# A change to a kernel

A Trainium2 kernel in raw Bass. Each change is traced through the code before it is run; then its result is given, and at the end why.

## The inputs

From the reference program:

~~~python
D_MODEL = 2048
BATCH = 1
SEQ = 512
DEPTH = 1
DEC_BATCH = 8
DEC_SEQ = 8
PAST_LEN = 2048
PAGE_SIZE = 128
ATT_HEADS = 16
ATT_HEAD_DIM = 64
D_ATT = ATT_HEADS * ATT_HEAD_DIM
Q_BLOCK = 128
D_SSM = D_MODEL
SSM_HEAD_DIM = 64
SSM_HEADS = D_SSM // SSM_HEAD_DIM
SSM_GROUPS = 8
SSM_STATE = 128
CONV_WIDTH = 4
CONV_DIM = D_SSM + 2 * SSM_GROUPS * SSM_STATE
SSD_CHUNK = 128
PEER_HEADS = 8
N_KEYS = 128
N_EXPERTS = N_KEYS * N_KEYS
PK_DIM = 256
PK_HALF = PK_DIM // 2
PK_TOPK = 16
PEER_BLOCK = 128
IN_SIZES = (D_ATT, D_ATT, D_ATT, ATT_HEADS, D_SSM, CONV_DIM, SSM_HEADS, D_MODEL, D_MODEL)
N_IN = 3 * D_ATT + ATT_HEADS + D_SSM + CONV_DIM + SSM_HEADS + 2 * D_MODEL
DEEPNORM_ALPHA = (2 * DEPTH) ** 0.25
DEEPNORM_BETA = (8 * DEPTH) ** -0.25
NORM_EPS = 1e-5
CACHE_FORGET_BIAS = 7.0
kernel_name = 'fox_mamba2_peer_hybrid_step'
~~~

The reference program's inputs, by name, type and shape:

~~~text
x_prompt: float32 [1, 512, 2048]
x_sample: float32 [8, 8, 2048]
cache_k: float32 [1, 160, 128, 16, 64]
cache_v: float32 [1, 160, 128, 16, 64]
cache_logf: float32 [1, 160, 128, 16]
state_ssm: float32 [1, 8, 32, 64, 128]
state_conv: float32 [1, 8, 3, 4096]
page_table: int32 [8, 16]
w_in: float32 [1, 2048, 13360]
b_fgate: float32 [1, 16]
conv_w: float32 [1, 4, 4096]
conv_b: float32 [1, 4096]
dt_bias: float32 [1, 32]
a_log: float32 [1, 32]
d_skip: float32 [1, 32]
ssm_norm_w: float32 [1, 2048]
w_br_att: float32 [1, 1024, 2048]
w_br_ssm: float32 [1, 2048, 2048]
w_out: float32 [1, 2048, 2048]
ln1_g: float32 [1, 2048]
ln1_b: float32 [1, 2048]
w_query: float32 [1, 2048, 2048]
sub_keys: float32 [1, 8, 2, 128, 128]
expert_u: float32 [1, 16384, 2048]
expert_v: float32 [1, 16384, 2048]
ln2_g: float32 [1, 2048]
ln2_b: float32 [1, 2048]
~~~

## The kernel

This version passes the check below. Parts that the changes do not touch are left out, as marked.

~~~python
from contextlib import ExitStack
import concourse.bass as bass
from concourse import mybir
F32 = mybir.dt.float32
F32R = mybir.dt.float32r
I32 = mybir.dt.int32
U32 = mybir.dt.uint32
ALU = mybir.AluOpType
ACT = mybir.ActivationFunctionType
AX = mybir.AxisListType.X
ds = bass.ds
P = 128
D = 2048
KT = D // P
TP, NB, TB = 512, 8, 8
TS = NB * TB
T = TP + TS
HALF = T // 2
AH, DH = 16, 64
DA = AH * DH
SH, SG, SR, SN = 32, 8, 4, 128
PAGES, PAGE = 16, 128
PH, NK, TOPK = 8, 128, 16
PICKS = PH * TOPK
ALPHA = 2.0 ** 0.25
# ... lines 26 to 32 stand in the diff
    def __init__(self, nc, ctx):
        self.nc, self.whole = nc, ctx
        self.ctx, self.sems = ExitStack(), []
    def pool_sem(self, name):
        return self.whole.enter_context(self.nc.semaphore(name))
    def sem(self, name):
        self.sems.append(self.ctx.enter_context(self.nc.semaphore(name)))
        return self.sems[-1]
    def run(self, stage, *args):
        self.last_ctx, self.last_sems = self.ctx, self.sems
        self.ctx, self.sems, self.held = ExitStack(), [], {}
        stage(self.nc, self, *args)
        self.last_ctx.close()
    def clear_last(self, pool):
        for s in self.last_sems:
            pool.sem_clear(s)
# ... lines 49 to 55 left out
    def hold(self, eng, name):
        if name not in self.held:
            self.held[name] = self.sem("held_" + name)
        eng.sem_inc(self.held[name], 1)
# ... lines 60 to 66 stand in the diff
    FIRST = 17
    SLOTS = 20
# ... lines 69 to 71 left out
    ROUNDS = (NT - FIRST) // SLOTS
# ... lines 73 to 78 stand in the diff
        xl = sb("a_xl", [P, KT, T], F32R)
        w = sb("a_w", [P, RING, KT * P])
# ... lines 81 to 88 left out
        w_in = [tl.sem(f"a_w_in{s}") for s in range(RING)]
        wh_out = tl.sem("a_wh_out")
        w_split = tl.sem("a_w_split")
        item_done = tl.sem("a_item_done")
        copied_a = tl.sem("a_copied_a")
        copied_v = tl.sem("a_copied_v")
        flight = tl.pool_sem("a_flight")
        stored = [tl.sem(f"a_stored{s}") for s in range(RING)]
# ... lines 97 to 99 left out
        spare = vout.rearrange("p b i n -> p (b i n)")
        m = sb("b_m", [64, T])
        e, u, l, c, cum, reset = [spare[0:64, i * T:(i + 1) * T] for i in range(6)]
        wf, ncum = e, u[0:AH, :]
        fac = spare[0:96, 6 * T:7 * T]
        facg = spare[:, 7 * T:7 * T + SG * 60].rearrange("p (g a q r) -> p g a q r", g=SG, a=5, q=3)
# ... lines 106 to 120 left out
        g_stored = tl.sem("b_stored")
# ... lines 122 to 127 left out
        sm = sb("d_sm", [P, 2, 4])
# ... lines 129 to 134 stand in the diff
        q_out = tl.sem("d_q_out")
# ... lines 136 to 147 left out
        stage = [flat(out[:, :, :]), flat(vout[:, 0, :, :]), flat(vout[:, 1, :, :]), flat(w[:, 2:4, :])]
        quarter = lambda x, q: x[:, 4 * q:4 * q + 4, :].rearrange("p k n -> p (k n)")
        def rounds(eng, body):
            for t in range(SLOTS):
                body(0, t)
            with eng.Fori(1, ROUNDS) as r:
                for t in range(SLOTS):
                    body(r, t)
        with nc.Block() as block:
            @block.sync
            def _(sp):
# ... lines 159 to 179 left out
                for k in range(2):
                    sp.dma_start(qa[DH + 1:DH + 2, k, :], io["ones_row"][:, 0:TP]).then_inc(d_const, 16)
# ... lines 182 to 195 stand in the diff
                    pe.wait_ge(w_split, it + 1)
                    if type(tau) is not int or tau >= 2:
                        pe.wait_ge(copied_a, tau - 1)
# ... lines 199 to 252 left out
                def body(r, t):
                    product(SLOTS * r + FIRST + t, SLOTS * r + FIRST + V_ITEMS + t, (FIRST + t) % 2, (FIRST + V_ITEMS + t) % 2)
                    s = step_of(t)
                    if s is not None:
                        scores(r, s)
                        if type(r) is not int or s >= 1:
                            turn(*back(r, s, 1))
                        if type(r) is not int or s >= 2:
                            values(*back(r, s, 2))
# ... lines 262 to 280 left out
            def _(act):
# ... lines 282 to 346 left out
                def copy_turned(r, s):
                    b = s % QB
                    n = (b + 1) * P
                    act.wait_ge(t_out, STEPS * r + s + 1)
# ... lines 351 to 356 stand in the diff
                    if s is not None and (type(r) is not int or r > 0 or s >= 1):
                        exps(*back(r, s, 1))
                    if not (last and t == SLOTS - 1):
                        split_late(*((r, t + 1) if t + 1 < SLOTS else (r + 1, 0)))
                    if s is not None and (type(r) is not int or r > 0 or s >= 2):
                        copy_turned(*back(r, s, 2))
                    if t % 5 == 3 and not (last and t == SLOTS - 2):
                        k = t // 5 + 1
# ... lines 365 to 370 stand in the diff
                    split_x(q)
# ... lines 372 to 399 left out
            def _(dve):
# ... lines 401 to 485 left out
                def output(h, k):
                    dve.wait_ge(pv_out, QB * h + QB)
# ... lines 488 to 493 stand in the diff
                    first = type(r) is int and r == 0
                    if s is not None and not (first and s == 0):
                        maximum(*back(r, s, 1))
                    if t % 5 == 0:
                        scale(4 * r + t // 5, t // 5, r)
                    if not (last and t == SLOTS - 1):
                        it = FIRST + V_ITEMS + t + 1
                        split(it, SLOTS * r + it + 1)
                    if s is not None and not (first and s == 0):
                        normalize(*back(r, s, 1))
# ... lines 504 to 509 stand in the diff
                split(1, 2)
                evict(0)
                dve.wait_ge(copied_a, 1)
# ... lines 513 to 520 left out
# ... lines 521 to 530 stand in the diff
                for t in range(SLOTS):
                    body(ROUNDS - 1, t, True)
# ... lines 533 to 536 left out
            def _(pool):
                def store(tau, r=0):
                    late = tau >= FIRST
                    pool.wait_ge(copied_a, SLOTS * r + tau + 1)
# ... lines 541 to 554 stand in the diff
                    tl.hold(pool, "a_pool")
# ... lines 556 to 565 stand in the diff
                        pool.wait_ge((v_copied_a, v_copied_v)[i % 2], (3, 2)[i % 2] * b + i // 2 + 1)
                        pool.dma_start(dr["v_tok"][t0 + skip:t0 + P, b * 512:b * 512 + 512], vout[skip:P, b, i, :]
# ... lines 568 to 583 stand in the diff
        pb = lambda n, s: ctx.enter_context(nc.psum_tensor(n, s, F32))
        ident = sb("c_ident", [P, P])
        mask_p = sb("c_mask_p", [P, P])
# ... lines 587 to 603 stand in the diff
        bmask = sb("c_bmask", [P, NB, P])
# ... lines 605 to 610 left out
        mo = sb("c_mo", [P, 2, T])
        ms = sb("c_ms", [P, T])
# ... lines 613 to 618 left out
# ... lines 619 to 632 stand in the diff
# ... lines 633 to 640 left out
        sel = sb("e_sel", [P, NB, HQ])
        maskn = sb("e_maskn", [P, TB])
# ... lines 643 to 653 stand in the diff
# ... lines 654 to 665 left out
# ... lines 666 to 685 stand in the diff
# ... lines 686 to 698 left out
        att_st = tl.sem("e_att_st")
# ... lines 700 to 713 stand in the diff
                        sp.dma_start(csb[:, g % 2, i, :], row.to_broadcast([P, T])).then_inc(loaded[g % 2], 16)
                def load_group(g):
                    k = g % 2
# ... lines 717 to 723 stand in the diff
                    sp.dma_start(kn[:, b % 2, :, :], dr["uT"][K0:K0 + 8, :, t0:t0 + TB].rearrange("a p n -> p a n")).then_inc(q_in[b % 2], 16)
                    sp.dma_start(ncn[:, b % 2, :], dr["ncum"][:, t0:t0 + TB]).then_inc(q_in[b % 2], 16)
# ... lines 726 to 732 stand in the diff
                sp.dma_start(tf[:, :, :], dr["facg"].rearrange("g p n -> p g n")).then_inc(const_in, 16)
# ... lines 734 to 739 left out
# ... lines 740 to 762 stand in the diff
# ... lines 763 to 765 left out
                    sp.dma_start(dr["attT"][:, :, TP + TB * g:TP + TB * g + TB].rearrange("a p n -> p a n"), oT[:, :, :]).then_inc(att_st, 16)
                    sp.wait_ge(group_done, g + 1)
# ... lines 768 to 781 stand in the diff
                        pool.wait_ge(k_used, n - RK + 1)
                    pool.indirect_dma_start(kr[:, n % RK, :], None, io["cache_k"],
                                            bass.IndirectOffsetOnAxis(ik[:, n:n + 1], axis=0)).then_inc(k_in[n % RK], 16)
                def page_v(b, c):
                    n = PAGES * b + c
                    if n >= RV:
# ... lines 788 to 800 stand in the diff
# ... lines 801 to 808 left out
# ... lines 809 to 838 stand in the diff
# ... lines 839 to 843 left out
                def before_matrix(g, c):
                    t0, n = CH[c]
# ... lines 846 to 867 left out
                def after_matrix(g, c):
                    t0, n = CH[c]
                    k, ck = g % 2, 5 * g + c
                    xc = xc2[:, k, :, :]
                    dve.wait_ge(y_out, ck + 1)
                    if c > 0:
                        v.tensor_tensor(t2[:, :, 0:n], p_o[:, :, 0:n], csj[:, k, :, t0:t0 + n], ALU.mult)
                        dve.drain()
# ... lines 876 to 882 stand in the diff
                            dve.wait_ge(h_st, 16 * (g - 1))
# ... lines 884 to 912 left out
                def normed(g):
                    dve.wait_ge(root_out, g + 1)
# ... lines 915 to 921 stand in the diff
                    if b:
                        dve.wait_ge(s_out, 4 * b)
# ... lines 924 to 934 stand in the diff
# ... lines 935 to 950 left out
                def outputs(b):
# ... lines 952 to 959 left out
# ... lines 960 to 983 stand in the diff
                    segments(g, 0)
# ... lines 985 to 992 stand in the diff
# ... lines 993 to 996 left out
# ... lines 997 to 1004 stand in the diff
# ... lines 1005 to 1011 left out
# ... lines 1012 to 1039 stand in the diff
                    k = g % 2
# ... lines 1041 to 1046 left out
                def decay(g, c):
# ... lines 1048 to 1054 stand in the diff
                        decay(g, c)
# ... lines 1056 to 1063 left out
                            decay(g, 4)
# ... lines 1065 to 1071 stand in the diff
                    if g < 7:
# ... lines 1073 to 1076 left out
            def _(pe):
                def tokens(g, c):
                    t0, n = CH[c]
# ... lines 1080 to 1086 stand in the diff
                    elif c:
# ... lines 1088 to 1092 left out
                def products(g, c):
# ... lines 1094 to 1099 left out
                    for j in range(2):
                        for i in range(2):
                            nc.tensor.matmul(p_y[:, j, 0:n], xpad[0:n, 2 * j + i, :], mm[0:n, 2 * j + i, 0:n],
# ... lines 1103 to 1108 stand in the diff
                                                        xc[:, 3, TP + TB * b:TP + TB * b + TB], start=True, stop=True)
# ... lines 1110 to 1135 left out
                def new_scores(b):
# ... lines 1137 to 1141 left out
                    nc.tensor.matmul(e_ps[:, 0, 0:TB], sel[0:AH, 0, :], ncn[:, b % 2, :], start=False, stop=True).then_inc(new_out, 1)
# ... lines 1143 to 1149 stand in the diff
                    for c in range(4 * u, 4 * u + 4):
# ... lines 1151 to 1223 left out
def front(nc, tl, io, dr):
# ... lines 1225 to 1227 left out
    RW = 3
# ... lines 1229 to 1233 left out
    with ExitStack() as ctx:
        place = lambda c, n, s, d=F32: c.enter_context(nc.sbuf_tensor(n, s, d))
        sb = lambda n, s: place(ctx, n, s)
# ... lines 1237 to 1257 left out
        gate, t2 = over(("f_gate", [P, 4, T]), ("f_t2", [P, T]))
# ... lines 1259 to 1268 left out
        const_in = tl.sem("f_const_in")
        gb_in = tl.sem("f_gb_in")
        w_in = [tl.sem(f"f_w_in{s}") for s in range(RW)]
        wh_out = tl.sem("f_wh_out")
        w_split = tl.sem("f_w_split")
# ... lines 1274 to 1401 left out
                def query(i):
                    m = i - Q1
                    g = m // NTL
                    lo, hi = COLS[g]
                    if m < 2:
                        pe.wait_ge(summed, (17, 20)[m])
                    if m >= 4:
                        pe.wait_ge(q_out, m - 3)
                    if m == 0:
                        pe.wait_ge(x1_split, 2)
                    if m == NTL:
                        pe.wait_ge(x1_split, 5)
                    for k in range(KT):
                        a, b = wh[:, i % 2, k * P:(k + 1) * P], wl[:, i % RW, k * P:(k + 1) * P]
                        xh, xl = x1h[g][:, k, :], x1l[:, k, lo:hi]
                        last = three(acc[:, m % 4, 0:hi - lo], ((a, xh), (a, xl), (b, xh)), k, 0, KT - 1)
                    last.then_inc(item_done, 1)
# ... lines 1419 to 1694 left out
def peer(nc, tl, io, dr):
    S = 2 * PH
# ... lines 1697 to 1707 left out
    with ExitStack() as ctx:
        sb = lambda n, s, d=F32: ctx.enter_context(nc.sbuf_tensor(n, s, d))
# ... lines 1710 to 1727 left out
        iota = sb("i_iota", [P, TOPK])
# ... lines 1729 to 1740 left out
        const_in = tl.sem("i_const_in")
# ... lines 1742 to 1771 left out
        slot = lambda j: place[j] % 2
        first_v = {0: P + HP, 4: 2 * P + HP, 1: 3 * P, 2: 4 * P, 3: 5 * P}
        h_flat = dr["Ha"].rearrange("a p n -> (a p n)").unsqueeze(1)
        with nc.Block() as block:
# ... lines 1776 to 1864 left out
                def gate(p):
                    j, n = ORDER[p], rows_of(ORDER[p])
                    act.wait_ge(best, p + 1)
                    nc.scalar.activation(gt[0:n, j, :], gt[0:n, j, :], ACT.Exp).then_inc(gate_e, 1)
# ... lines 1869 to 2126 left out
            def _(pool):
# ... lines 2128 to 2158 left out
                for p in range(2, 5):
                    j = ORDER[p]
                    for u in range(8):
                        nj, nu = (j, u + 1) if u < 7 else (j + 1, 0)
                        for k in range(UN):
                            if nj < 4:
                                pick(nj, UN * nu + k)
                            kk = UN * u + k
# ... lines 2167 to 2174 stand in the diff
    dr = dict(dr)
    dr["v_heads"] = dr["v_tok"].rearrange("t (h d) -> h t d", d=DH)
# ... lines 2177 to 2184 stand in the diff
    import numpy as np
# ... lines 2186 to 2194 left out
    w_in = a["w_in"][0]
    cut = np.cumsum([0, DA, DA, DA, AH, D, 4096, SH, D, D])
# ... lines 2197 to 2210 stand in the diff
    gate_par[32:64, 1] = a["a_log"][0]
# ... lines 2212 to 2215 left out
    cache_f = back(a["cache_logf"][0]).transpose(0, 2, 1).reshape(pool * AH, PAGE)
# ... lines 2217 to 2226 left out
    arrays = {
# ... lines 2228 to 2231 left out
# ... lines 2232 to 2238 stand in the diff
        "pages_by_head": np.repeat(a["page_table"][:, ::-1], AH, axis=0),
# ... lines 2240 to 2249 left out
    io = {n: nc.dram_tensor("in_" + n, w.shape, mb.dt.from_np(w.dtype), kind="ExternalInput").ap() for n, w in arrays.items()}
    dr = {n: nc.dram_tensor("out_" + n, s, F32, kind="ExternalOutput").ap() for n, s in OUTS.items()}
    dr.update({n: nc.dram_tensor("tmp_" + n, s, F32, kind="Internal").ap() for n, s in SCRATCH.items()})
# ... lines 2253 to 2255 left out
    kk = o["kT_out"].reshape(DA, T).T
# ... lines 2257 to 2264 stand in the diff
            c(ssm_p), c(conv[:3].reshape(1, 1, 3, 4096)),
            c(kk[TP:].reshape(1, NB, TB, AH, DH)), c(vv[TP:].reshape(1, NB, TB, AH, DH)), c(lf[TP:].reshape(1, NB, TB, AH)),
            c(ssm_s), c(conv[3:].reshape(1, NB, 3, 4096)))
~~~

## The check

Each version is built for the chip and then run in the instruction-level simulator with its race detector on. The run must end, and the outputs must be finite and agree with the reference within bounds. A version can fail by a data race, a semaphore race, a deadlock, NaN or inf, wrong values, a read of memory that it has not written, or a refusal by the build. The simulator fills memory that was never written with NaN and refuses most reads of bytes that still belong to an earlier tile. The race detector takes semaphore waits and drains, with what follows from them, as order. Queue order serves between TensorE's matmuls and transposes, except in the row-tile case below; on another engine it does not order a compute instruction's write after an earlier compute instruction's read, whatever the distance. It also counts as data races, when nothing orders them, two engines on one PSUM bank and 32-partition quadrant, reads included; two matmuls from different row tiles of one tiling mode into one bank and quadrant; and two Pool instructions in which different Q7 cores both read or both write the same 16 partitions, the cores being counted from each operand's start partition. A wait on an engine's compute instruction covers its earlier compute instructions. Most reads of SBUF or PSUM bytes last written under another tensor's name are refused, padding included.

## Change 1, to the kernel above

~~~diff
--- before.py
+++ after.py
@@ -26,7 +26,7 @@
 EPS = 1e-5
 NEG = -1e30
 LOW = -3.0e38
-MISC, Q0, K0, Z0, X0, B0, C0, GA0, GS0 = 0, 1, 9, 17, 33, 49, 57, 65, 81
+MISC, Q0, K0, X0, B0, C0, Z0, GA0, GS0 = 0, 1, 9, 17, 33, 41, 49, 65, 81
 NT = 97
 TT = [(i * P, min(P, T - i * P)) for i in range(5)]
 class Tools:
@@ -60,7 +60,7 @@
 def diagonal(ap, rows, width, blocks, start, size):
     v = ap.rearrange("p (j c) -> p j c", c=width + 2 * size)
     return v[rows[0]:rows[1], 0:blocks, start:start + size]
-def project_and_prompt(nc, tl, io, dr):
+def project_and_prompt(nc, tl, io, dr, rev, ik):
     RING = 4
     VB = KT // 4
     V_ITEMS = 2 * VB
@@ -73,6 +73,9 @@
     VT = [(t0 if n == P else T - P, P - n) for t0, n in TT]
     item_of = lambda tau: tau if tau == 0 else tau + V_ITEMS
     step_of = lambda t: None if t % 5 == 4 else 4 * (t // 5) + t % 5
+    CONV = [t for t in range(SLOTS) if t % 5 in (1, 3)]
+    PLAIN = [t for t in range(SLOTS) if t % 5 not in (1, 3)]
+    tile_of = lambda r, t: X0 + 8 * r + CONV.index(t) if t in CONV else Z0 + 12 * r + PLAIN.index(t)
     with ExitStack() as ctx:
         sb = lambda n, s, d=F32: ctx.enter_context(nc.sbuf_tensor(n, s, d))
         xh = sb("a_xh", [P, KT, T], F32R)
@@ -129,6 +132,28 @@
         o = sb("d_o", [DH, 2, TP])
         ident = sb("d_ident", [P, P])
         mask = sb("d_mask", [P, P])
+        with ExitStack() as below:
+            pg, lane, pf = [below.enter_context(nc.sbuf_tensor(*one)) for one in (
+                ("g_pg", [P, NB * PAGES], I32), ("g_lane", [P, NB * PAGES], I32), ("g_pf", [P, PAGES], I32))]
+        cv = sb("f_cv", [P, 2, T])
+        late = 7 * T + SG * 60
+        samp = spare[:, late:late + NB * (3 + TB)].rearrange("p (b t) -> p b t", t=3 + TB)
+        late = late + NB * (3 + TB)
+        tail = spare[:, late:late + 2 * (3 + 3 * NB)].rearrange("p (k n) -> p k n", k=2)
+        late = late + 2 * (3 + 3 * NB)
+        cp = spare[:, late:late + 4 * (5 + 3 * NB)].rearrange("p (k n) -> p k n", k=4)
+        cp_in = [tl.sem(f"f_cp_in{k}") for k in range(4)]
+        conv_sum = tl.sem("f_conv_sum")
+        conv_out = tl.sem("f_conv_out")
+        x_flight = tl.pool_sem("f_flight")
+        x_stored = tl.sem("f_stored")
+        il = sb("g_il", [P, PAGES], I32)
+        one = sb("g_one", [P, 1])
+        lf = spare[:, 0:PAGES * PAGE]
+        pg_in = tl.sem("g_pg_in")
+        lane_out = tl.sem("g_lane_out")
+        index_out = tl.sem("g_index_out")
+        lf_in = tl.pool_sem("g_lf_in")
         p_s, p_t, p_o = acc[:, 4:6, :], acc[:, 6, :], acc[:, 7, :]
         d_const = tl.sem("d_const_in")
         loaded = [tl.sem(f"d_loaded{k}") for k in range(2)]
@@ -182,14 +207,23 @@
                     sp.dma_start(ka[DH:DH + 1, k, :], io["ones_row"][:, 0:TP]).then_inc(d_const, 16)
                 for i in range(3, V_ITEMS):
                     load_v(i)
+                sp.dma_start(pg[:, :], io["pages"].rearrange("b c -> (b c)").unsqueeze(0).to_broadcast([P, NB * PAGES])
+                             ).then_inc(pg_in, 16)
+                sp.dma_start(pf[:, :], io["pages_by_head"]).then_inc(pg_in, 16)
                 for tau in range(1, FIRST):
                     load_tile(tau)
-                with sp.Fori(0, ROUNDS) as r:
-                    for t in range(SLOTS):
-                        it = FIRST + V_ITEMS + t
-                        sp.wait_ge(w_split, SLOTS * r + it - RING + 1)
-                        sp.dma_start(w[:, it % RING, :], io["w_in"][ds(SLOTS * r + FIRST + t, 1)].rearrange("a p k n -> (a p) (k n)")
-                                     ).then_inc(w_in[it % RING], 16)
+                def body(r, t):
+                    it = FIRST + V_ITEMS + t
+                    sp.wait_ge(w_split, SLOTS * r + it - RING + 1)
+                    sp.dma_start(w[:, it % RING, :], io["w_in"][ds(tile_of(r, t), 1)].rearrange("a p k n -> (a p) (k n)")
+                                 ).then_inc(w_in[it % RING], 16)
+                    if t in CONV:
+                        c = CONV.index(t)
+                        if type(r) is not int or c >= 4:
+                            sp.wait_ge(conv_sum, 8 * r + c - 3)
+                        sp.dma_start(cp[:, c % 4, :], io["conv_par"][ds(8 * r + c, 1)].rearrange("a p n -> (a p) n")
+                                     ).then_inc(cp_in[c % 4], 16)
+                rounds(sp, body)
             @block.tensor
             def _(pe):
                 def product(tau, it, slot, wslot):
@@ -351,6 +385,9 @@
                     if type(r) is not int or STEPS * r + s >= 2:
                         act.wait_ge(pv_out, STEPS * r + s - 1)
                     nc.scalar.copy(pT[:, s % 2, 0:b + 1, :], p_t[:, 0:n].rearrange("p (j q) -> p j q", q=P)).then_inc(tc_out, 1)
+                def silu(r, c):
+                    act.wait_ge(conv_sum, 8 * r + c + 1)
+                    nc.scalar.activation(cv[:, c % 2, :], cv[:, c % 2, :], ACT.Silu).then_inc(conv_out, 1)
                 back = lambda r, s, n: (r, s - n) if s >= n else (r - 1, s - n + STEPS)
                 def body(r, t, last=False):
                     s = step_of(t)
@@ -365,6 +402,8 @@
                         if type(r) is not int or 4 * r + k >= 2:
                             act.wait_ge(pv_out, STEPS * r + 4 * k - 4)
                         load_head(4 * r + k, k, r)
+                    if t - 1 in CONV:
+                        silu(r, CONV.index(t - 1))
                     evict_late(r, t)
                 split(0)
                 for q in range(4):
@@ -488,6 +527,31 @@
                     if type(h) is not int or h >= 2:
                         dve.wait_ge(o_stored, h - 1)
                     v.tensor_copy(o[:, k % 2, :], p_o[0:DH, :]).then_inc(o_out, 1)
+                def conv(r, t):
+                    c = CONV.index(t)
+                    slot = (FIRST + t) % RING
+                    raw, xc, par4 = out[:, slot, :], cv[:, c % 2, :], cp[:, c % 4, :]
+                    tap = lambda j: par4[:, j:j + 1]
+                    sv = xc[:, TP:T].rearrange("p (b t) -> p b t", t=TB)
+                    rv = raw[:, TP:T].rearrange("p (b t) -> p b t", t=TB)
+                    dve.drain()
+                    dve.wait_ge(copied_a, SLOTS * r + FIRST + t + 1)
+                    dve.wait_ge(cp_in[c % 4], 32 * r + 16 * (c // 4) + 16)
+                    if type(r) is not int or c >= 2:
+                        dve.wait_ge(x_stored, 8 * r + c - 1)
+                    v.tensor_copy(samp[:, :, 0:3], par4[:, 5:5 + 3 * NB].rearrange("p (b c) -> p b c", c=3))
+                    v.tensor_copy(samp[:, :, 3:3 + TB], rv)
+                    v.tensor_copy(tail[:, c % 2, 0:3], raw[:, TP - 3:TP])
+                    v.tensor_copy(tail[:, c % 2, 3:3 + 3 * NB].rearrange("p (b c) -> p b c", c=3), rv[:, :, TB - 3:TB])
+                    v.tensor_scalar(xc[:, 0:TP], raw[:, 0:TP], tap(3), par4[:, 4:5], ALU.mult, ALU.add)
+                    dve.drain()
+                    v.tensor_scalar(sv, samp[:, :, 3:3 + TB], tap(3), par4[:, 4:5], ALU.mult, ALU.add)
+                    for j in range(3):
+                        i = 3 - j
+                        dve.drain()
+                        v.scalar_tensor_tensor(xc[:, i:TP], raw[:, 0:TP - i], tap(j), xc[:, i:TP], ALU.mult, ALU.add)
+                        last = v.scalar_tensor_tensor(sv, samp[:, :, j:j + TB], tap(j), sv, ALU.mult, ALU.add)
+                    last.then_inc(conv_sum, 1)
                 back = lambda r, s, n: (r, s - n) if s >= n else (r - 1, s - n + STEPS)
                 def body(r, t, last=False):
                     s = step_of(t)
@@ -504,6 +568,25 @@
                     if t % 5 == 2 and not (first and t == 2):
                         output(4 * r + t // 5 - 1, t // 5 - 1)
                     evict(FIRST + t, r)
+                    if t in CONV:
+                        conv(r, t)
+                def page_indices():
+                    v.memset(one[:, :], 1.0)
+                    dve.wait_ge(lane_out, 1)
+                    dve.wait_ge(pg_in, 32)
+                    v.tensor_scalar(ik[:, :], pg[:, :], float(PAGE), None, ALU.mult)
+                    v.tensor_scalar(il[:, :], pf[:, :], float(AH), None, ALU.mult)
+                    dve.drain()
+                    v.tensor_scalar(pf[:, :], lane[:, 0:PAGES], AH - 1, None, ALU.bitwise_and)
+                    v.tensor_tensor(ik[:, :], ik[:, :], lane[:, :], ALU.add)
+                    dve.drain()
+                    v.tensor_tensor(il[:, :], il[:, :], pf[:, :], ALU.add)
+                    dve.drain().then_inc(index_out, 1)
+                def forget_sums():
+                    dve.wait_ge(lf_in, 16 * PAGES)
+                    v.tensor_tensor_scan(rev[:, :], one[:, :].to_broadcast([P, PAGES * PAGE]), lf, 0.0, ALU.mult, ALU.add)
+                    dve.drain()
+                    v.tensor_tensor(rev[:, :], rev[:, :], lf, ALU.subtract)
                 split(0, 1)
                 for q in range(4):
                     split_x(q)
@@ -521,10 +604,14 @@
                 for tau in range(1, FIRST):
                     split(item_of(tau) + 1, item_of(tau) + 2)
                     gates(tau)
+                    if tau == 12:
+                        page_indices()
                     evict(tau)
                 dve.wait_ge(d_const, 96)
                 for t in range(SLOTS):
                     body(0, t)
+                    if t == 14:
+                        forget_sums()
                 with dve.Fori(1, ROUNDS - 1) as r:
                     for t in range(SLOTS):
                         body(r, t)
@@ -541,14 +628,19 @@
                     pool.wait_ge(copied_v, SLOTS * r + tau + 1)
                     if tau == 0:
                         pool.wait_ge(m_out, 1)
+                    if late and tau - FIRST in CONV:
+                        pool.wait_ge(conv_sum, 8 * r + CONV.index(tau - FIRST) + 1)
+                        pool.sem_inc(stored[tau % RING], 16)
+                        return
                     if late:
                         tl.hold(pool, "a_pool")
-                        pool.dma_start(dr["uT"][ds(SLOTS * r + tau, 1)].rearrange("a p n -> (a p) n"), out[:, tau % RING, :]).then_inc(flight, 16)
+                        pool.dma_start(dr["uT"][ds(tile_of(r, tau - FIRST), 1)].rearrange("a p n -> (a p) n"), out[:, tau % RING, :]).then_inc(flight, 16)
+                        pool.wait_ge(flight, 16 * 12 * r + 16 * (FIRST + 8 + PLAIN.index(tau - FIRST) + 1))
                     else:
                         pool.dma_start(dr["uT"][tau], out[:, tau % RING, :]).then_inc(flight, 16)
                         if K0 <= tau < K0 + 8:
                             pool.dma_start(dr["kT_out"][tau - K0], out[:, tau % RING, :]).then_inc(flight, 16)
-                    pool.wait_ge(flight, 16 * SLOTS * r + 16 * (tau + 1) + 16 * min(max(tau - K0 + 1, 0), 8))
+                        pool.wait_ge(flight, 16 * (tau + 1) + 16 * min(max(tau - K0 + 1, 0), 8))
                     pool.sem_inc(stored[tau % RING], 16)
                 def store_head(h, k):
                     pool.wait_ge(o_out, h + 1)
@@ -556,10 +648,21 @@
                     pool.dma_start(dr["attT_heads"][ds(h, 1), :, 0:TP].rearrange("a p n -> (a p) n"), o[:, k % 2, :]).then_inc(o_flight, 16)
                     pool.wait_ge(o_flight, 16 * h + 16)
                     pool.sem_inc(o_stored, 1)
+                def store_conv(r, c):
+                    pool.wait_ge(conv_out, 8 * r + c + 1)
+                    tl.hold(pool, "a_pool")
+                    pool.dma_start(dr["xcT"][ds(8 * r + c, 1)].rearrange("a p n -> (a p) n"), cv[:, c % 2, :]).then_inc(x_flight, 16)
+                    tl.hold(pool, "a_pool")
+                    pool.dma_start(dr["convT"][ds(8 * r + c, 1)].rearrange("a p n -> (a p) n"), tail[:, c % 2, :]).then_inc(x_flight, 16)
+                    pool.wait_ge(x_flight, 32 * 8 * r + 32 * c + 32)
+                    pool.sem_inc(x_stored, 1)
                 def body(r, t):
+                    if t - 1 in CONV:
+                        store_conv(r, CONV.index(t - 1))
                     store(FIRST + t, r)
                     if t % 5 == 3 and not (type(r) is int and r == 0 and t == 3):
                         store_head(4 * r + t // 5 - 1, t // 5 - 1)
+                nc.gpsimd.iota(lane[:, :], pattern=[[0, NB * PAGES]], base=0, channel_multiplier=1).then_inc(lane_out, 1)
                 store(0)
                 for b in range(2):
                     for i, (t0, skip) in enumerate(VT):
@@ -568,16 +671,21 @@
                                        ).then_inc(v_stored, 16)
                 for tau in range(1, FIRST):
                     store(tau)
+                pool.wait_ge(index_out, 1)
+                pool.wait_ge(g_stored, 80)
+                for c in range(PAGES):
+                    pool.indirect_dma_start(lf[:, c * PAGE:(c + 1) * PAGE], None, io["cache_f"],
+                                            bass.IndirectOffsetOnAxis(il[:, c:c + 1], axis=0)).then_inc(lf_in, 16)
                 rounds(pool, body)
                 store_head(AH - 1, AH - 1)
                 pool.wait_ge(g_stored, 80)
-def mamba_and_samples(nc, tl, io, dr):
+def mamba_and_samples(nc, tl, io, dr, rev, ik):
     FACN = 5 * 3 * SR
-    GC = 24
-    RK, RV = 6, 4
+    GC = 4
+    RK, RV = 6, 8
     HQ = AH * TB
     QS, VS = HQ // 4, DA // 4
-    NLOAD = 16 * (1 + 4 + 1)
+    NLOAD = 16 * (1 + 4)
     CH = [(i * P, P) for i in range(4)] + [(TP, TS)]
     with ExitStack() as ctx:
         sb = lambda n, s, d=F32: ctx.enter_context(nc.sbuf_tensor(n, s, d))
@@ -587,17 +695,13 @@
         mask_s = sb("c_mask_s", [TS, TS])
         seqm = sb("c_seqm", [TS, NB])
         ones = sb("c_ones", [P, P])
-        raw = sb("c_raw", [P, 4, T])
-        old = sb("c_old", [P, 4, NB, 3])
         gc = sb("c_gc", [P, SG, GC])
         tf = sb("c_tf", [P, SG, FACN])
         z = sb("c_z", [P, 2, 2, T])
         csb = sb("c_csb", [P, 2, SR, T])
         csj = sb("c_csj", [P, 2, 2, T])
         h0 = sb("c_h0", [P, 2, NB, 2 * P])
-        samp = sb("c_samp", [P, 4, NB, 3 + TB])
         xc2 = sb("c_xc", [P, 2, 4, T])
-        tail = sb("c_tail", [P, 4, 3 + NB * 3])
         xpad = sb("c_xpad", [P, SR, P])
         xst = sb("c_xst", [P, 2 * P])
         btok = sb("c_btok", [P, P])
@@ -619,14 +723,6 @@
         kn = sb("e_kn", [P, 2, 8, TB])
         vn = sb("e_vn", [TB, DA])
         ncn = sb("e_ncn", [AH, 2, TB])
-        pg = sb("e_pg", [P, NB * PAGES], I32)
-        lane = sb("e_lane", [P, NB * PAGES], I32)
-        ik = sb("e_ik", [P, NB * PAGES], I32)
-        pf = sb("e_pf", [P, PAGES], I32)
-        il = sb("e_il", [P, PAGES], I32)
-        lf = sb("e_lf", [P, PAGES * PAGE])
-        rev = sb("e_rev", [P, PAGES * PAGE])
-        one = sb("e_one", [P, 1])
         qp = sb("e_qp", [P, 8 * (P + 2 * TB)])
         kr = sb("e_kr", [P, RK, DA])
         vr = sb("e_vr", [P, RV, DA])
@@ -643,11 +739,9 @@
         e_ps = pb("e_ps", [P, 4, 512])
         const_in = tl.sem("c_const_in")
         loaded = [tl.sem(f"c_loaded{k}") for k in range(2)]
+        h0_in = [tl.sem(f"c_h0_in{k}") for k in range(2)]
         gc_in = tl.sem("c_gc_in")
-        raw_in = tl.sem("c_raw_in")
-        padded = tl.sem("c_padded")
-        conv_sum = tl.sem("c_conv_sum")
-        conv_out = tl.sem("c_conv_out")
+        xc_in = [tl.sem(f"c_xc_in{k}") for k in range(2)]
         exp_out = tl.sem("c_exp_out")
         z_out = tl.sem("c_z_out")
         tok_out = tl.sem("c_tok_out")
@@ -666,20 +760,14 @@
         n_free = tl.sem("c_n_free")
         root_out = tl.sem("c_root_out")
         group_done = tl.sem("c_group_done")
-        tail_st = tl.sem("c_tail_st")
         m_st = tl.sem("c_m_st")
         h_st = tl.sem("c_h_st")
         s_st = tl.sem("c_s_st")
-        pg_in = tl.sem("e_pg_in")
-        lane_out = tl.sem("e_lane_out")
-        index_out = tl.sem("e_index_out")
         q_in = [tl.sem(f"e_q_in{k}") for k in range(2)]
         v_new_in = tl.sem("e_v_new_in")
-        lf_in = tl.sem("e_lf_in")
         k_in = [tl.sem(f"e_k_in{s}") for s in range(RK)]
         v_in = [tl.sem(f"e_v_in{s}") for s in range(RV)]
         q_out = tl.sem("e_q_out")
-        rev_out = tl.sem("e_rev_out")
         k_used = tl.sem("e_k_used")
         v_used = tl.sem("e_v_used")
         new_out = tl.sem("e_new_out")
@@ -700,14 +788,11 @@
         with nc.Block() as block:
             @block.sync
             def _(sp):
-                sp.dma_start(pg[:, :], io["pages"].rearrange("b c -> (b c)").unsqueeze(0).to_broadcast([P, NB * PAGES])
-                             ).then_inc(pg_in, 16)
-                sp.dma_start(pf[:, :], io["pages_by_head"]).then_inc(pg_in, 16)
-                def load_raw(g):
-                    sp.dma_start(raw[:, 0:2, :], dr["uT"][X0 + 2 * g:X0 + 2 * g + 2].rearrange("a p n -> p a n")).then_inc(raw_in, 16)
-                    for j, t0 in ((2, B0), (3, C0)):
-                        sp.dma_start(raw[:, j, :], dr["uT"][t0 + g]).then_inc(raw_in, 16)
-                    sp.dma_start(old[:, :, :, :].rearrange("p a b c -> p (a b c)"), io["conv_old"][g]).then_inc(raw_in, 16)
+                def load_xc(g):
+                    k = g % 2
+                    sp.dma_start(xc2[:, k, 0:2, :], dr["xcT"][2 * g:2 * g + 2].rearrange("a p n -> p a n")).then_inc(xc_in[k], 16)
+                    for j, t0 in ((2, B0 - X0), (3, C0 - X0)):
+                        sp.dma_start(xc2[:, k, j, :], dr["xcT"][t0 + g]).then_inc(xc_in[k], 16)
                 def load_sums(g):
                     for i in range(SR):
                         row = dr["cs"][SR * g + i:SR * g + i + 1, :]
@@ -717,7 +802,7 @@
                     sp.dma_start(z[:, k, :, :], dr["uT"][Z0 + 2 * g:Z0 + 2 * g + 2].rearrange("a p n -> p a n")).then_inc(loaded[k], 16)
                     if g >= 2:
                         sp.wait_ge(s_st, 16 * (g - 1))
-                    sp.dma_start(h0[:, k, :, :], io["ssm_old"][g]).then_inc(loaded[k], 16)
+                    sp.dma_start(h0[:, k, :, :], io["ssm_old"][g]).then_inc(h0_in[k], 16)
                 def load_new(b):
                     t0 = TP + TB * b
                     sp.dma_start(q[:, b % 2, :, :], dr["uT"][Q0:Q0 + 8, :, t0:t0 + TB].rearrange("a p n -> p a n")).then_inc(q_in[b % 2], 16)
@@ -726,7 +811,7 @@
                 def load_v(b):
                     t0 = TP + TB * b
                     sp.dma_start(vn[:, :], dr["v_tok"][t0:t0 + TB, :]).then_inc(v_new_in, 16)
-                load_raw(0)
+                load_xc(0)
                 sp.dma_start(gc[:, :, :], io["group_par"].rearrange("g p n -> p g n")).then_inc(gc_in, 16)
                 load_new(0)
                 sp.dma_start(ident[:, :], io["ident"]).then_inc(const_in, 16)
@@ -740,23 +825,16 @@
                 load_new(1)
                 load_sums(1)
                 load_group(1)
-                sp.wait_ge(padded, 1)
-                sp.dma_start(dr["convT"][0], tail[:, :, :].rearrange("p a n -> p (a n)")).then_inc(tail_st, 16)
-                sp.wait_ge(conv_sum, 4)
-                load_raw(1)
+                load_xc(1)
                 for g in range(8):
                     k = g % 2
-                    if g < 7:
-                        sp.wait_ge(padded, g + 2)
-                        sp.dma_start(dr["convT"][g + 1], tail[:, :, :].rearrange("p a n -> p (a n)")).then_inc(tail_st, 16)
                     sp.wait_ge(u_free, 4 * g + 4)
                     sp.dma_start(dr["ssm_pT"][g], hT[:, k, :]).then_inc(h_st, 16)
                     sp.dma_start(dr["ssm_sT"][g], h0[:, k, :, :]).then_inc(s_st, 16)
                     if g < 6:
                         load_sums(g + 2)
                     if g < 6:
-                        sp.wait_ge(conv_sum, 4 * g + 8)
-                        load_raw(g + 2)
+                        load_xc(g + 2)
                     sp.wait_ge(o_out, g + 1)
                     if g < 7:
                         load_v(g + 1)
@@ -768,14 +846,10 @@
                     sp.dma_start(dr["mT"][2 * g:2 * g + 2].rearrange("a p n -> p a n"), mo[:, :, :]).then_inc(m_st, 16)
                     if g < 6:
                         load_group(g + 2)
-                for s in (tail_st, h_st, s_st, m_st, att_st):
+                for s in (h_st, s_st, m_st, att_st):
                     sp.wait_ge(s, 128)
             @block.gpsimd
             def _(pool):
-                g = nc.gpsimd
-                g.iota(lane[:, :], pattern=[[0, NB * PAGES]], base=0, channel_multiplier=1).then_inc(lane_out, 1)
-                tl.clear_last(pool)
-                pool.wait_ge(index_out, 1)
                 def page_k(b, c):
                     n = PAGES * b + c
                     if n >= RK:
@@ -788,13 +862,9 @@
                         pool.wait_ge(v_used, n - RV + 1)
                     pool.indirect_dma_start(vr[:, n % RV, :], None, io["cache_v"],
                                             bass.IndirectOffsetOnAxis(ik[:, n:n + 1], axis=0)).then_inc(v_in[n % RV], 16)
-                def forgets(c):
-                    pool.indirect_dma_start(lf[:, c * PAGE:(c + 1) * PAGE], None, io["cache_f"],
-                                            bass.IndirectOffsetOnAxis(il[:, c:c + 1], axis=0)).then_inc(lf_in, 16)
-                for c in range(PAGES):
-                    forgets(c)
                 for c in range(RK):
                     page_k(0, c)
+                tl.clear_last(pool)
                 for b in range(NB):
                     more = b + 1 < NB
                     for c in range(RK, PAGES):
@@ -809,30 +879,6 @@
             @block.vector
             def _(dve):
                 v = nc.vector
-                def conv_edges(g):
-                    dve.wait_ge(raw_in, 64 * g + 64)
-                    if g:
-                        dve.wait_ge(tail_st, 16 * g)
-                    for a in range(4):
-                        v.tensor_copy(samp[:, a, :, 0:3], old[:, a, :, :])
-                        v.tensor_copy(samp[:, a, :, 3:3 + TB], raw[:, a, TP:T].rearrange("p (b t) -> p b t", t=TB))
-                        v.tensor_copy(tail[:, a, 0:3], raw[:, a, TP - 3:TP])
-                    dve.drain()
-                    for a in range(4):
-                        last = v.tensor_copy(tail[:, a, 3:3 + 3 * NB].rearrange("p (b c) -> p b c", c=3), samp[:, a, :, TB:TB + 3])
-                    last.then_inc(padded, 1)
-                def conv(g, a):
-                    xc = xc2[:, g % 2, :, :]
-                    tap = lambda j: gc[:, g, 4 * a + j:4 * a + j + 1]
-                    sv = xc[:, a, TP:T].rearrange("p (b t) -> p b t", t=TB)
-                    v.tensor_scalar(xc[:, a, 0:TP], raw[:, a, 0:TP], tap(3), gc[:, g, 16 + a:17 + a], ALU.mult, ALU.add)
-                    v.tensor_scalar(sv, samp[:, a, :, 3:3 + TB], tap(3), gc[:, g, 16 + a:17 + a], ALU.mult, ALU.add)
-                    for j in range(3):
-                        s = 3 - j
-                        dve.drain()
-                        v.scalar_tensor_tensor(xc[:, a, s:TP], raw[:, a, 0:TP - s], tap(j), xc[:, a, s:TP], ALU.mult, ALU.add)
-                        last = v.scalar_tensor_tensor(sv, samp[:, a, :, j:j + TB], tap(j), sv, ALU.mult, ALU.add)
-                    last.then_inc(conv_sum, 1)
                 def segments(g, c):
                     t0, n = CH[c]
                     k = g % 2
@@ -876,7 +922,7 @@
                         v.tensor_tensor(t2[:, :, 0:n], p_y[:, :, 0:n], t2[:, :, 0:n], ALU.add)
                         dve.drain()
                     for j in range(2):
-                        v.scalar_tensor_tensor(y[:, j, t0:t0 + n], xc[:, j, t0:t0 + n], gc[:, g, 20 + j:21 + j],
+                        v.scalar_tensor_tensor(y[:, j, t0:t0 + n], xc[:, j, t0:t0 + n], gc[:, g, j:j + 1],
                                                (p_y if c == 0 else t2)[:, j, 0:n], ALU.mult, ALU.add)
                     if c == 0:
                         if g >= 2:
@@ -915,7 +961,7 @@
                     v.reciprocal(ms[:, :], ms[:, :])
                     dve.drain()
                     for j in range(2):
-                        v.scalar_tensor_tensor(mo[:, j, :], z[:, g % 2, j, :], gc[:, g, 22 + j:23 + j], ms[:, :], ALU.mult, ALU.mult)
+                        v.scalar_tensor_tensor(mo[:, j, :], z[:, g % 2, j, :], gc[:, g, 2 + j:3 + j], ms[:, :], ALU.mult, ALU.mult)
                     dve.drain().then_inc(group_done, 1)
                 def query(b):
                     dve.wait_ge(q_in[b % 2], 48 * (b // 2) + 48)
@@ -924,11 +970,6 @@
                     v.tensor_scalar(diagonal(qp, (0, DH), P, 8, 0, TB), q[0:DH, b % 2, :, :], DH ** -0.5, None, ALU.mult)
                     v.tensor_scalar(diagonal(qp, (DH, P), P, 8, TB, TB), q[DH:P, b % 2, :, :], DH ** -0.5, None, ALU.mult)
                     dve.drain().then_inc(q_out, 1)
-                def forget_sums():
-                    dve.wait_ge(lf_in, 16 * PAGES)
-                    v.tensor_tensor_scan(rev[:, :], one[:, :].to_broadcast([P, PAGES * PAGE]), lf[:, :], 0.0, ALU.mult, ALU.add)
-                    dve.drain()
-                    v.tensor_tensor(rev[:, :], rev[:, :], lf[:, :], ALU.subtract).then_inc(rev_out, 1)
                 def new_scores(b):
                     dve.wait_ge(new_out, b + 1)
                     v.tensor_tensor(sn[:, :], e_ps[:, 0, 0:TB], maskn[:, :], ALU.add)
@@ -960,24 +1001,10 @@
                     dve.drain().then_inc(d_out, 1)
                 v.memset(xpad[:, :, :], 0.0)
                 v.memset(qp[:, :], 0.0)
-                v.memset(one[:, :], 1.0)
-                dve.wait_ge(lane_out, 1)
-                dve.wait_ge(pg_in, 32)
-                v.tensor_scalar(ik[:, :], pg[:, :], float(PAGE), None, ALU.mult)
-                v.tensor_scalar(il[:, :], pf[:, :], float(AH), None, ALU.mult)
                 dve.drain()
-                v.tensor_scalar(pf[:, :], lane[:, 0:PAGES], AH - 1, None, ALU.bitwise_and)
-                v.tensor_tensor(ik[:, :], ik[:, :], lane[:, :], ALU.add)
-                dve.drain()
-                v.tensor_tensor(il[:, :], il[:, :], pf[:, :], ALU.add)
-                dve.drain().then_inc(index_out, 1)
-                conv_edges(0)
+                query(0)
+                dve.wait_ge(const_in, 128)
                 dve.wait_ge(gc_in, 16)
-                for a in range(4):
-                    conv(0, a)
-                query(0)
-                forget_sums()
-                dve.wait_ge(const_in, 128)
                 for g in range(8):
                     new_scores(g)
                     dve.wait_ge(exp_out, g + 1)
@@ -985,8 +1012,6 @@
                     before_matrix(g, 0)
                     matrix(g, 0)
                     segments(g, 1)
-                    if g < 7:
-                        conv_edges(g + 1)
                     after_matrix(g, 0)
                     before_matrix(g, 1)
                     matrix(g, 1)
@@ -997,8 +1022,6 @@
                     before_matrix(g, 2)
                     matrix(g, 2)
                     segments(g, 3)
-                    if g < 7:
-                        conv(g + 1, 2)
                     after_matrix(g, 2)
                     before_matrix(g, 3)
                     matrix(g, 3)
@@ -1012,28 +1035,18 @@
                     if g < 7:
                         query(g + 1)
                     after_matrix(g, 4)
-                    if g < 7:
-                        conv(g + 1, 3)
                     for u in range(2):
                         sample_states(g, u)
-                    if g < 7:
-                        conv(g + 1, 0)
                     for u in range(2, 4):
                         sample_states(g, u)
                     gated(g)
-                    if g < 7:
-                        conv(g + 1, 1)
                     mean_square(g)
                     outputs(g)
                 normed(7)
             @block.scalar
             def _(act):
-                def conv(g):
+                def gate(g):
                     k = g % 2
-                    xc = xc2[:, k, :, :]
-                    for i, a in enumerate((2, 3, 0, 1) if g else range(4)):
-                        act.wait_ge(conv_sum, 4 * g + i + 1)
-                        nc.scalar.activation(xc[:, a, :], xc[:, a, :], ACT.Silu).then_inc(conv_out, 1)
                     act.wait_ge(loaded[k], NLOAD * (g // 2) + NLOAD)
                     nc.scalar.activation(z[:, k, :, :], z[:, k, :, :], ACT.Silu).then_inc(z_out, 1)
                 def decays(g):
@@ -1048,7 +1061,7 @@
                     t0, n = CH[c]
                     act.wait_ge(seg_out, 5 * g + c + 1)
                     nc.scalar.activation(seg[0:n, :, 0:n], seg[0:n, :, 0:n], ACT.Exp).then_inc(decay_out, 1)
-                conv(0)
+                gate(0)
                 decays(0)
                 for g in range(8):
                     for c in range(4):
@@ -1065,7 +1078,7 @@
                     act.wait_ge(tn_out, g + 1)
                     nc.scalar.copy(pnT[:, :], e_ps[0:TB, 3, 0:P]).then_inc(tnc_out, 1)
                     if g < 7:
-                        conv(g + 1)
+                        gate(g + 1)
                     act.wait_ge(l_out, g + 1)
                     act.wait_ge(o_out, g + 1)
                     nc.scalar.mul(ov[:, :], e_ps[:, 0, 0:VS], st[:, 11:12]).then_inc(oc_out, 1)
@@ -1080,7 +1093,7 @@
                     k, ck = g % 2, 5 * g + c
                     xc = xc2[:, k, :, :]
                     if c == 0:
-                        pe.wait_ge(conv_out, 4 * g + 4)
+                        pe.wait_ge(xc_in[g % 2], 48 * (g // 2) + 48)
                         if g:
                             pe.wait_ge(u_free, 4 * g)
                             pe.wait_ge(n_free, g)
@@ -1103,6 +1116,7 @@
                                              start=(i == 0), stop=(i == 1))
                     pe.wait_ge(b_out, ck + 1)
                     if c == 4:
+                        pe.wait_ge(h0_in[k], 16 * (g // 2) + 16)
                         for j in range(2):
                             for b in range(NB):
                                 last = nc.tensor.matmul(p_o[:, j, TB * b:TB * b + TB], h0[:, k, b, j * P:(j + 1) * P],
@@ -1143,7 +1157,6 @@
                 def scores(b, u):
                     if u == 0:
                         pe.wait_ge(sn_out, b + 1)
-                        pe.wait_ge(rev_out, 1)
                     if u == 2 and b:
                         pe.wait_ge(d_out, b)
                     bank = e_ps[:, u, :]
@@ -2167,8 +2180,8 @@
                             if not (j == 1 and kk < R):
                                 gather(first_v[j] + kk, io["expert_v"], ei[:, j, kk:kk + 1])
 OUTS = {"y": (T, D), "kT_out": (8, P, T), "v_tok": (T, DA), "logfT": (AH, T), "ssm_pT": (SG, P, 2 * P),
-        "ssm_sT": (SG, P, NB, 2 * P), "convT": (SG, P, 4 * 27)}
-SCRATCH = {"uT": (NT, P, T), "cum": (AH, T), "ncum": (AH, T), "cs": (SH, T), "facg": (SG, P, 60), "mT": (KT, P, T),
+        "ssm_sT": (SG, P, NB, 2 * P), "convT": (32, P, 27)}
+SCRATCH = {"uT": (NT, P, T), "xcT": (32, P, T), "cum": (AH, T), "ncum": (AH, T), "cs": (SH, T), "facg": (SG, P, 60), "mT": (KT, P, T),
            "attT": (8, P, T), "mixT": (KT, P, T), "x1": (T, D), "x1T": (KT, P, T), "qT": (KT, P, T),
            "Ha": (P, P, 3 * P)}
 def build(nc, io, dr):
@@ -2177,8 +2190,13 @@
     dr["attT_heads"] = dr["attT"].rearrange("a (h p) n -> (a h) p n", p=DH)
     whole = ExitStack()
     tl = Tools(nc, whole)
-    for stage in (project_and_prompt, mamba_and_samples, front, peer):
-        tl.run(stage, io, dr)
+    with ExitStack() as both:
+        rev = both.enter_context(nc.sbuf_tensor("e_rev", [P, PAGES * PAGE], F32))
+        ik = both.enter_context(nc.sbuf_tensor("e_ik", [P, NB * PAGES], I32))
+        tl.run(project_and_prompt, io, dr, rev, ik)
+        tl.run(mamba_and_samples, io, dr, rev, ik)
+    tl.run(front, io, dr)
+    tl.run(peer, io, dr)
     tl.close()
     whole.close()
 def kernel(**inputs):
@@ -2197,14 +2215,11 @@
     q, k, v, fg, z, xbc, dt, ga, gs = (w_in[:, cut[i]:cut[i + 1]] for i in range(9))
     zeros = lambda *s: np.zeros(s, f32)
     misc = np.concatenate([fg, zeros(D, 16), dt, zeros(D, 64)], axis=1)
-    w_all = np.concatenate([misc, q, k, z, xbc, ga, gs], axis=1)
-    def group4(w):
-        t = w.reshape((32, P) + w.shape[1:])
-        pick = np.array([[2 * g, 2 * g + 1, 16 + g, 24 + g] for g in range(SG)])
-        return np.moveaxis(t[pick], 2, 1)
+    w_all = np.concatenate([misc, q, k, xbc, z, ga, gs], axis=1)
     pairs = lambda w: w.reshape(SG, 2, P).transpose(0, 2, 1)
-    group_par = np.concatenate([group4(a["conv_w"][0].T).reshape(SG, P, 16), group4(a["conv_b"][0]).reshape(SG, P, 4),
-                                pairs(np.repeat(a["d_skip"][0], 64)), pairs(a["ssm_norm_w"][0])], axis=2)
+    conv_par = np.concatenate([a["conv_w"][0].T, a["conv_b"][0][:, None], a["state_conv"][0].transpose(2, 0, 1).reshape(4096, 3 * NB)],
+                              axis=1).reshape(32, P, 5 + 3 * NB)
+    group_par = np.concatenate([pairs(np.repeat(a["d_skip"][0], 64)), pairs(a["ssm_norm_w"][0])], axis=2)
     gate_par = zeros(64, 2)
     gate_par[0:AH, 0] = a["b_fgate"][0]
     gate_par[32:64, 0] = a["dt_bias"][0]
@@ -2232,7 +2247,7 @@
         "seqm": (np.arange(TS)[:, None] // TB == np.arange(NB)[None, :]).astype(f32),
         "sel_hq": (np.arange(P)[:, None, None] == AH * np.arange(NB)[None, :, None] + np.arange(P)[None, None, :] // TB).astype(f32),
         "iota16": np.broadcast_to(np.arange(TOPK, dtype=f32), (P, TOPK)),
-        "conv_old": group4(a["state_conv"][0].transpose(2, 0, 1)).reshape(SG, P, 4 * NB * 3),
+        "conv_par": conv_par,
         "group_par": group_par,
         "ssm_old": a["state_ssm"][0].reshape(NB, SG, 2 * P, SN).transpose(1, 3, 0, 2),
         "cache_k": cache_k, "cache_v": cache_v, "cache_f": cache_f, "pages": a["page_table"][:, ::-1],
@@ -2257,8 +2272,7 @@
     vv, lf = o["v_tok"], o["logfT"].T
     ssm_p = o["ssm_pT"].transpose(0, 2, 1).reshape(1, 1, SH, 64, SN)
     ssm_s = o["ssm_sT"].transpose(2, 0, 3, 1).reshape(1, NB, SH, 64, SN)
-    order = np.argsort(np.array([[2 * g, 2 * g + 1, 16 + g, 24 + g] for g in range(SG)]).ravel())
-    conv = o["convT"].reshape(SG, P, 4, 27).transpose(0, 2, 1, 3).reshape(32, P, 27)[order].reshape(4096, 27).T
+    conv = o["convT"].reshape(4096, 27).T
     c = np.ascontiguousarray
     return (c(o["y"][:TP].reshape(1, TP, D)), c(o["y"][TP:].reshape(NB, TB, D)),
             c(kk[:TP].reshape(1, 1, TP, AH, DH)), c(vv[:TP].reshape(1, 1, TP, AH, DH)), c(lf[:TP].reshape(1, 1, TP, AH)),
~~~

### Trace

1. The diff, hunk by hunk.
 - Tile constants: X0, B0, C0 become 17, 33, 41 and Z0 becomes 49.
 - `project_and_prompt` gains `rev, ik`, the lists `CONV`/`PLAIN` and `tile_of`.
 - Stage one gains `g_pg`, `g_lane`, `g_pf` (scoped), `f_cv`, `g_il`, `g_one`, views of `vout` (`samp`, `tail`, `cp`, `lf`) and semaphores.
 - SP loads pages, tiles by `tile_of`, and `conv_par`. ACT adds `silu`.
 - DVE adds `conv`, `page_indices`, `forget_sums`. Pool adds `iota`, `store_conv`, the forget gathers and new `flight` counts.
 - Stage two drops the convolution and index work, loads `xcT` into `c_xc`, splits `h0_in` off `loaded`, and sets GC 4, RV 8.
 - The shape of `convT`, the body of `build` and the host packing change, and `xcT` is added.

2. Tile numbering. `t % 5 in (1, 3)` over 20 slots gives 1,3,6,8,11,13,16,18: 8 CONV and 12 PLAIN. ROUNDS = (97-17)/20 = 4, so 32 conv tiles are 17..48 and 48 plain tiles are 49..96. The host order `misc, q, k, xbc, z, ga, gs` agrees. Closed.

3. Views of `vout`. The spare row has 2*5*512 = 5120 floats if `VT` has five blocks, as it does. `late` = 4032+480 = 4512; `samp` ends at 4600, `tail` at 4654, `cp` at 4770. They fit and miss `facg`. `lf` takes 0..2048, over `e`, `u`, `l` and part of `c`.

4. Who still uses 0..2048 when the gathers land? Pool does `wait_ge(g_stored, 80)` first, so the gate result stores are complete. Could that wait hang? The gates run for tau 1..16 on DVE, before the round bodies, and the printed end of SP shows no gate stores after its rounds. The issuing lines are left out. Nothing printed makes them depend on Pool's rounds.

5. Can `cp` be loaded while V rows are still being stored? At r=0, t=1, SP waits `w_split` 26-4+1 = 23. Item 22 is split at tau=13, after `gates(1..12)`, which already write the same `vout`. The wait inside `gates` is left out, but that reuse predates the change. No fault is shown.

6. Scoped tensors. `f_cv` (4608 bytes) lies over `g_pg`, `g_lane`, `g_pf` (1088 bytes). Their last readers are in `page_indices` at tau=12, which waits `lane_out` 1 and `pg_in` 32 and ends in `dve.drain()`. The first `cv` write is in `conv(0,1)`, later on DVE and behind its own drain. All 576 columns of a `cv` slot are written before Silu: 0:512 and the sample view. `il` and `one` stand after `cv`, so they survive.

7. `page_indices`: `il` reads `pf`, drain, then `pf` is overwritten; `ik` and `il` are updated after drains. Pool waits `index_out`. SP issues the page loads before `load_tile(1)`, and iota is Pool's first instruction. No cycle.

8. `conv` internals. It starts with a drain, covering DVE's own half of `out` and earlier reads of `samp`. `copied_a` >= 20r+17+t+1 covers ACT's half. `samp` copies are drained before the sample multiply, and each of the three tap steps has a drain before it. `conv_sum` sits on the last instruction and covers the earlier ones.

9. `cp_in`: slot c%4 is filled twice a round. Threshold 32r+16(c//4)+16 gives 16 and 32 in round 0, and 112 and 128 in round 3. SP refills after `conv_sum` >= 8r+c-3, which is conv c-4; at r=1, c=0 this is 5. SP is only about four weight tiles ahead, and conv c-4 lies nine or more tiles back, so it does not block.

10. Ring `out`: a CONV tile is released by `pool.wait_ge(conv_sum, ...)` then `sem_inc(stored, 16)`, the same step as before. Plain stores: 17 early plus 8 for K is 25, then 12 a round. The wait at r=0, index 0 is 16*26. Correct.

11. `cv`/`tail` reuse. The condition is `type(r) is not int or c >= 2`, but DVE's last round is peeled: `body(ROUNDS - 1, t, True)` with int r=3. There c=0 and c=1 skip the `x_stored` wait. Is anything else ordering them? For c=0 (t=1), the old user is conv 22 at round 2, t=16. Pool stores it at the start of body t=17, waits `x_flight`, and only afterwards does `store` raise `stored` for tile t=17. DVE's `evict` at round 3, t=1 reuses the `out` slot four tiles back, exactly round 2, t=17.

12. For c=1 (t=3), conv 23 at t=18 is stored in Pool body t=19 before `stored` for t=19; the evict at t=3 reuses that slot. Both are covered with no slack. The evict's wait is left out, but it must precede overwriting a ring slot that Pool's DMA reads, and `conv` also waits ACT's evict of the same slot. The missing wait closes through `stored`.

13. Cross-engine cycle test. ACT body t does exps, split, copy_turned, `silu(t-1)`, evict. DVE body t does maximum, split, normalize, evict, then `conv(t)` waiting ACT's evict. ACT's needs at t are DVE steps before `conv(t)`, or conv(t-1). PE `turn` needs normalize, also before conv. `x_stored` asks only for c-2, five tiles back or so. No cycle. The last conv is t=18; Silu and store fall in t=19.

14. `forget_sums` waits `lf_in` 256 after body t=14, while the gathers precede Pool's rounds. The scan is drained before the subtraction, and later conv drains complete `rev`. `rev` and `ik` keep their allocation and names across both stages.

15. Stage two. `load_xc` has three DMAs, 48 per parity; PE waits 48(g//2)+48 at c=0. DVE reads `xc` after `y_out`, so it inherits that. Refill g+2 comes after `u_free` 4g+4, raised by sample work that follows `after_matrix(g,4)`. `NLOAD` = 80 matches z plus four rows. PE waits `h0_in` 16(g//2)+16 at c=4, and DVE's `sample_states` follows `y_out` of c=4. `gc` columns 0..1 and 2..3 match the host.

16. With `padded`, `conv_*`, `rev_out` and `tail_st` gone, no printed waiter remains. The `qp` memset is drained before `query(0)`. RV=8 only loosens `v_used`; the `v_in` counts are left out.

17. Host and output: 4+1+24 = 29 columns; the tail is 3+24 = 27, with sample columns TB-3..TB. `reshape(4096, 27).T` matches the natural tile order.

18. Space. Stage two drops about 21 KB besides the moved `rev`/`ik` and adds 16384 bytes for `vr`. Stage one grows by about 13 KB; its total cannot be formed since the sizes of `wh`, `wl` and others are left out. A second `f_flight` in `front` cannot be excluded either.

19. Weighing: no printed line yields a certain fault. The riskiest access is the round 3 write of `cv` and `tail` without `x_stored`, closed by Pool raising `stored` after its `x_flight` wait. The residual risk is stage-one space, then a race in left-out gate lines. The forecast is a pass.

Verdict before the run: it passes the check (chance of passing: 76 in 100).

### Result

The version passed the check.

## Why change 1 passed

A near version failed with a data race:

~~~text
RaceCondition: Single-core race (core 0)
WRITE(e_qp) without proper synchronization with prior op WRITE(e_qp) which is DVE instruction #982, but this WRITE is only synchronized with DVE instructions through #980.
Prior Instruction I-11947 : DVE Memset out=[dt.float32@e_qp_set:[[1152, 128], [1, 1152]]] mode=Const constant=0 
[cut]
~~~

From that version to this one:

~~~diff
--- before.py
+++ after.py
@@ -1002,4 +1002,5 @@
                 v.memset(xpad[:, :, :], 0.0)
                 v.memset(qp[:, :], 0.0)
+                dve.drain()
                 query(0)
                 dve.wait_ge(const_in, 128)
~~~

The easiest place to break was the start of the second stage's vector stream. `v.memset(qp[:, :], 0.0)` zeroes all 8*(128+16) = 1152 columns of `e_qp`, and `query(0)` then writes scaled queries into diagonal blocks of the same columns. `query` first waits on `q_in`, which counts loads by SP and orders nothing against the vector engine's own memset.

Before the change, the page-index block stood between the two, with three drains. The change moves that block to stage one, and the convolution that followed it is gone too, so `query(0)` comes almost directly after the memset. The `dve.drain()` kept between them is now the order.

The near version differs only by lacking that line. Its message says WRITE on `e_qp` against a prior WRITE, the Memset with row `[1, 1152]`, instruction #982, while the later write is synchronized only through #980. The later write is likely the first `tensor_scalar` of `query(0)`, since the message is cut before naming it.

The deciding rule is the checker's, seen in the message: two overlapping writes on the vector engine need a wait or a drain, not queue order. The Trainium skill (VectorE) measures a missing semaphore only for same-engine read-after-write. What the near version would do on a chip is not run.

The trace in hindsight. The forecast was right. Step 16 decided it, briefly: "The `qp` memset is drained before `query(0)`" is the line the near version lacks. It did not note that the removed index block's three drains had covered the pair before, and step 19 ranked the round 3 writes of `cv` and `tail` as riskier. Recounted and right: `cp` ends at 4770, the SP threshold is 23 with item 22 split at tau=13, the `flight` wait is 16*26, and `cv` holds 4608 bytes. Steps 4, 5, 12, 15 and 18 rested partly on left-out lines. The pass settles for the simulator the doubts about stage-one space, the `f_flight` name, the gate-side reuse of `vout` and the skipped `x_stored` waits.

To carry over. When a block is moved out from between a memset and a later write of the same buffer on the vector engine, list the drains that go with it and check that one still stands between the two writes.
